# A change to a kernel

A Trainium2 kernel in Tile. Each change is traced through the code before it is run; then its result is given, and at the end why.

## The inputs

From the reference program:

~~~python
D_MODEL = 1024
BATCH = 1
SEQ = 1024
DEPTH = 1
N_MIXERS = 4
QBLOCK = 128
NORM_EPS = 1e-6
NEG_BIG = -1e30
F32 = jnp.float32
DA_HEADS = 8
DA_HEAD_DIM = 64
DA_IN_WIDTH = 3 * DA_HEADS * 2 * DA_HEAD_DIM
NSA_HEADS = 16
NSA_KV_GROUPS = 2
NSA_HEAD_DIM = 64
NSA_QBLOCK = 64
CMP_BLOCK = 32
CMP_STRIDE = 16
CMP_HIDDEN = 256
SEL_BLOCK = 64
N_SELECT = 8
WINDOW = 512
NSA_IN_WIDTH = NSA_HEADS * NSA_HEAD_DIM + 6 * NSA_KV_GROUPS * NSA_HEAD_DIM + 3 * NSA_HEADS
GDN_HEADS = 8
GDN_HEAD_DIM = 128
GDN_CHUNK = 64
GDN_IN_WIDTH = 4 * GDN_HEADS * GDN_HEAD_DIM + 2 * GDN_HEADS
CONV_WIDTH = 4
LRU_WIDTH = D_MODEL
LRU_BLOCKS = 4
LRU_C = 8.0
N_GROUPS = 4
EXPERTS_PER_GROUP = 4
N_EXPERTS = N_GROUPS * EXPERTS_PER_GROUP
TOP_K_IN_GROUP = 2
D_EXPERT = 512
kernel_name = 'hybrid_interleaved_diffattn_nsa_gdn_rglru_hmoe'
~~~

The reference program's inputs, by name, type and shape:

~~~text
x: float32 [1, 1024, 1024]
norm_mix: float32 [1, 1024]
norm_ffn: float32 [1, 1024]
da_w_in: float32 [1, 1024, 3072]
da_q_norm: float32 [1, 64]
da_k_norm: float32 [1, 64]
da_lambda_q1: float32 [1, 64]
da_lambda_k1: float32 [1, 64]
da_lambda_q2: float32 [1, 64]
da_lambda_k2: float32 [1, 64]
da_subln: float32 [1, 128]
da_w_out: float32 [1, 1024, 1024]
nsa_w_in: float32 [0, 1024, 1840]
nsa_q_norm: float32 [0, 64]
nsa_k_norm: float32 [0, 3, 64]
nsa_cmp_pos: float32 [0, 2, 32, 64]
nsa_cmp_w1: float32 [0, 2, 2048, 256]
nsa_cmp_w2: float32 [0, 2, 256, 64]
nsa_w_out: float32 [0, 1024, 1024]
gdn_w_in: float32 [0, 1024, 4112]
gdn_conv_w: float32 [0, 4, 3072]
gdn_a_log: float32 [0, 8]
gdn_dt_bias: float32 [0, 8]
gdn_out_norm: float32 [0, 128]
gdn_w_out: float32 [0, 1024, 1024]
lru_w_in: float32 [0, 1024, 2048]
lru_conv_w: float32 [0, 4, 1024]
lru_conv_b: float32 [0, 1024]
lru_w_a: float32 [0, 4, 256, 256]
lru_b_a: float32 [0, 1024]
lru_w_x: float32 [0, 4, 256, 256]
lru_b_x: float32 [0, 1024]
lru_lambda: float32 [0, 1024]
lru_w_out: float32 [0, 1024, 1024]
moe_w_group: float32 [1, 1024, 4]
moe_b_group: float32 [1, 4]
moe_w_router: float32 [1, 1024, 16]
moe_b_router: float32 [1, 16]
moe_w_gate: float32 [1, 16, 1024, 512]
moe_w_up: float32 [1, 16, 1024, 512]
moe_w_down: float32 [1, 16, 512, 1024]
~~~

## The kernel

This version passes the check below. Parts that the changes do not touch are left out, as marked.

~~~python
from contextlib import ExitStack
import concourse.bass as bass
import concourse.tile as tile
from concourse import mybir
from concourse._compat import with_exitstack
F32 = mybir.dt.float32
F32R = mybir.dt.float32r
BF = mybir.dt.bfloat16
I32 = mybir.dt.int32
AF = mybir.ActivationFunctionType
OP = mybir.AluOpType
AX = mybir.AxisListType
PSUM = bass.MemoryType.PSUM
DRAM = bass.MemoryType.DRAM
T = 1024
D = 1024
H = 8
NT = T // 128
NK = D // 128
LAMBDA_INIT = 0.2
EPS = 1e-6
NE = 16
FE = 512
CAP = 140
REM = CAP - 128
XW = D + NE
RSQRT_MAGIC = 0x5F3759DF
@with_exitstack
def trunk_layer_kernel(ctx, tc, a, out):
    nc = tc.nc
    vec, act, pool, pe, sp = nc.vector, nc.scalar, nc.gpsimd, nc.tensor, nc.sync
    ctx.enter_context(tc.manual_schedule())
    cst = ctx.enter_context(tc.tile_pool(name="cst", bufs=1))
    dram = ctx.enter_context(tc.tile_pool(name="dram", bufs=1, space=DRAM))
    def f(ap):
        return ap.bitcast(F32)
    uid = [0]
    def rsqrt(src, n, pl, tag, eng=None, bufs=2):
        eng = eng or pool
        t = pl.tile([128, 2, n], F32, name="rs_" + tag, bufs=bufs)
        y, u = t[:, 0], t[:, 1]
        eng.tensor_scalar(y.bitcast(I32), src.bitcast(I32), -0.5, float(RSQRT_MAGIC), op0=OP.mult, op1=OP.add)
        for _ in range(3):
            eng.tensor_mul(u, y, y)
            if eng is pool:
                eng.tensor_mul(u, u, src)
                eng.tensor_scalar(u, u, -0.5, 1.5, op0=OP.mult, op1=OP.add)
                eng.tensor_mul(y, y, u)
            else:
                eng.scalar_tensor_tensor(u, u, -0.5, src, op0=OP.mult, op1=OP.mult)
                eng.scalar_tensor_tensor(y, u, 1.5, y, op0=OP.add, op1=OP.mult)
        return y
    ident = cst.tile([128, 128], F32, name="ident")
    pool.memset(ident, 0.0)
    pool.affine_select(ident, ident, pattern=[[1, 128]], compare_op=OP.not_equal, fill=1.0,
                       base=0, channel_multiplier=-1)
    o_dram = dram.tile([H - 2, 128, T], F32, name="o_dram")
    xn_dram = dram.tile([T, XW], F32, name="xn_dram")
    xin = a["x"].rearrange("b (t p) d -> (b t) p d", p=128)
    w_in = a["da_w_in"].rearrange("o (c p) (s h e) -> p (o c) s h e", p=128, s=3, h=H)
    big = ctx.enter_context(tc.tile_pool(name="big", bufs=1))
    wp = ctx.enter_context(tc.tile_pool(name="wp", bufs=11))
    def big_tile(shape, dt, name, apart=False):
        return big.tile(shape, dt, name=name, tag="b8x" if apart else "b8", bufs=2 if apart else 6)
    def w_tile(shape, dt, name):
        return wp.tile(shape, dt, name=name, tag="w")
    rt = ctx.enter_context(tc.tile_pool(name="rt", bufs=1))
    wr = rt.tile([128, NK, 20], F32, name="wr")
    b20 = rt.tile([128, 20], F32, name="b20")
    gcol = rt.tile([128, NK], F32, name="gcol")
    ramp = rt.tile([128, 4], F32, name="ramp")
    before = rt.tile([128, 128], BF, name="before")
    ones = rt.tile([128, 128], BF, name="ones")
    slot1 = rt.tile([128, CAP], BF, name="slot1")
    tokp = rt.tile([128, NT, 4], BF, name="tokp")
    dump = rt.tile([128, 2], F32, name="dump")
    rmask = rt.tile([128, 4], F32, name="rmask")
    thr = rt.tile([128, 8], F32, name="thr")
    rank1 = rt.tile([128, NT, NE], F32, name="rank1")
    cnt1 = rt.tile([128, NE], F32, name="cnt1")
    ia = rt.tile([128, NE, 4], F32, name="ia")
    ir = rt.tile([128, 4, 4], F32, name="ir")
    gidx = rt.tile([128, NE + 4], I32, name="gidx")
    sidx = rt.tile([128, NE + 4], I32, name="sidx")
    nround = rt.tile([128, 1], I32, name="nround")
    def routing_constants():
# ... lines 87 to 95 left out
        pool.iota(ramp, pattern=[[-1, 4]], base=4, channel_multiplier=0, **imp)
        pool.iota(thr, pattern=[[CAP, 8]], base=CAP, channel_multiplier=0, **imp)
        pool.iota(slot1, pattern=[[1, CAP]], base=1, channel_multiplier=0, **imp)
        pool.iota(dump[:, 0:1], pattern=[[0, 1]], base=T, channel_multiplier=1, **imp)
        pool.iota(dump[:, 1:2], pattern=[[0, 1]], base=-T, channel_multiplier=-1, **imp)
        pool.memset(ones, 1.0)
        pool.affine_select(before, ones, pattern=[[1, 128]], compare_op=OP.is_gt, fill=0.0,
                           base=0, channel_multiplier=-1)
# ... lines 104 to 113 left out
    FIRST, REST = order[:2], (range(1, 4), range(5, NE))
    def index_masks(t):
        pm = w_tile([128, NE * CAP], BF, "pm")
        def main(e):
            vec.tensor_scalar(pm[:, e * 128:e * 128 + 128], slot1[:, :128], rank1[:, t, e:e + 1], None,
                              op0=OP.is_equal)
        def rem():
            vec.tensor_tensor(pm[:, NE * 128:].rearrange("p (b j s) -> p b j s", b=4, j=4),
                              slot1[:, None, None, 128:].to_broadcast([128, 4, 4, REM]),
                              rank1[:, t].rearrange("p (j b) -> p b j", b=4)[:, :, :, None].to_broadcast([128, 4, 4, REM]),
                              op=OP.is_equal)
        return pm, [lambda e=e: main(e) for e in FIRST] + [rem] + [lambda e=e: main(e) for r in REST for e in r]
    def index_add(t, pm, ps_pool, tag, first, part=None, bufs=1):
        ps = ps_pool.tile([128, NE + 4, 4], F32, name="ix", tag=tag, bufs=bufs)
        parts = {None: [range(NE)], 0: [range(e, e + 1) for e in FIRST], 1: REST}[part]
        for r in parts:
            for e in r:
                pe.matmul(ps[:, e], lhsT=pm[:, e * 128:e * 128 + 128], rhs=tokp[:, t], start=True, stop=True)
        if part != 1:
            for b in range(4):
                m = NE * 128 + b * 4 * REM
                pe.matmul(ps[:4 * REM, NE + b], lhsT=pm[:, m:m + 4 * REM], rhs=tokp[:, t], start=True, stop=True)
        if first:
            vec.tensor_copy(ia, ps[:, :NE])
            vec.tensor_copy(ir[:4 * REM], ps[:4 * REM, NE:])
            return
        for r in parts:
            es = slice(r[0], r[-1] + 1)
            vec.tensor_add(ia[:, es], ps[:, es], ia[:, es])
        if part != 1:
            vec.tensor_add(ir[:4 * REM], ps[:4 * REM, NE:], ir[:4 * REM])
    def gather_index(lo, hi):
        src, p = (ia[:, lo:hi], 128) if hi <= NE else (ir, 4 * REM)
        u = rt.tile([128, NE], F32, name="ixu", bufs=2)[:p, :hi - lo]
        vec.scalar_tensor_tensor(u, src[:p, :, 0], 128.0, src[:p, :, 1], op0=OP.mult, op1=OP.add)
        vec.tensor_copy(gidx[:p, lo:hi], u)
    def scatter_index():
        for p, lo, n, src in ((128, 0, NE, ia), (4 * REM, NE, 4, ir)):
            u = rt.tile([128, 2, NE], F32, name="ixs", bufs=2)
            tok, d = u[:p, 0, :n], u[:p, 1, :n]
            vec.scalar_tensor_tensor(tok, src[:p, :, 0], 128.0, src[:p, :, 1], op0=OP.mult, op1=OP.add)
            vec.tensor_scalar(d, src[:p, :, 2], dump[:p, 1:2], dump[:p, 0:1], op0=OP.mult, op1=OP.add)
            vec.tensor_add(sidx[:p, lo:lo + n], tok, d)
    hT = {}
    es_ps, es_att = ExitStack(), ExitStack()
    psS = es_ps.enter_context(tc.tile_pool(name="psS", bufs=2, space=PSUM))
    psQ = es_ps.enter_context(tc.tile_pool(name="psQ", bufs=1, space=PSUM))
    att = es_att.enter_context(tc.tile_pool(name="att", bufs=1))
    bias = att.tile([128, T], F32, name="bias")
# ... lines 163 to 166 left out
    W = {}
    WC = ((0, 3), (3, 6), (6, 8))
    def load_w(h):
        for j, (c0, c1) in enumerate(WC):
            if j < 2:
                r = w_tile([128, 3, 384], F32, "wraw")
            else:
                r = att.tile([128, 2, 384], F32, name="wraw2")
            for c in range(c0, c1):
                sp.dma_start(r[:, c - c0].rearrange("p (s e) -> p s e", s=3), w_in[:, c, :, h, :])
            W["r", h, j] = r
    def split_w(h, c):
        j = c // 3
        if c % 3 == 0:
            W["H", h, j] = w_tile([128, 3, 384], F32R, "wH")
            W["L", h, j] = w_tile([128, 3, 384], F32R, "wL")
        wh, wl, r = W["H", h, j][:, c % 3], W["L", h, j][:, c % 3], W["r", h, j][:, c % 3]
        g = gm[:, c:c + 1]
        act.activation(wh, r, AF.Copy, scale=g)
        vec.scalar_tensor_tensor(wl, r, g, f(wh), op0=OP.mult, op1=OP.subtract)
    xt, RX = {}, {}
    def load_x(t):
        xt[t] = w_tile([128, D], F32, "xraw")
        sp.dma_start(xt[t], xin[t])
    def norm_x(tiles, eng):
        n = len(tiles)
        ss = att.tile([128, 2], F32, name="ssx", bufs=2)[:, :n]
        for i, t in enumerate(tiles):
            sq = att.tile([128, D], F32, name="sqx", tag="pdT", bufs=2)
            act.activation(sq, xt[t], AF.Square, accum_out=ss[:, i:i + 1])
        eng.tensor_scalar(ss, ss, 1.0 / D, EPS, op0=OP.mult, op1=OP.add)
        r = rsqrt(ss, n, att, f"x{n}", eng, 8)
        for i, t in enumerate(tiles):
            RX[t] = r[:, i:i + 1]
    def transpose_x(t):
# ... lines 202 to 204 left out
        if t % 2 and t < 4:
            p8 = psS.tile([128, NK, 128], F32, name="tp8", tag="sc")
        for g in range(2):
            ps = p8[:, 4 * g:4 * g + 4] if t % 2 and t < 4 else psQ.tile([128, 4, 128], F32, name="tp", bufs=2)
# ... lines 209 to 212 left out
        for ps, hh, hl in both:
            act.activation(hh, ps, AF.Copy)
        for ps, hh, hl in both:
            vec.tensor_sub(hl, ps, f(hh))
    gm8 = att.tile([NK, 128], F32, name="gm8")
    sp.dma_start(gm8, a["norm_mix"].rearrange("o (c p) -> (o c) p", p=128))
    gm = att.tile([128, NK], F32, name="gm")
    gq = att.tile([128, 2], F32, name="gq")
    sub08 = cst.tile([128, 1], F32, name="sub08")
    nlam = cst.tile([128, 1], F32, name="nlam")
    AH, AL, KM, VV = {}, {}, {}, {}
    ALS = [att.tile([128, 2, 2, 128], F32R, name=f"AL{i}") for i in range(2)]
    for al in ALS:
        for c in range(2):
            other = slice(64 * (1 - c), 64 * (2 - c))
            vec.tensor_scalar(al[other, c], ident[other, None, :].to_broadcast([64, 2, 128]), 0.0, None, op0=OP.mult)
    QK, SS = {}, {}
    LEAD = 4
    def qkv(h, t, part):
        if part == 0:
            if h == 0 and t < LEAD and t % 2:
                qkv.ps = psQ.tile([128, 384], F32, name="qkv", tag="po", bufs=1)
            elif (8 * h + t >= LEAD and (t - LEAD) % NT in (0, 2)):
                qkv.ps = psS.tile([128, 384], F32, name="qkv", tag="sc")
            else:
                qkv.ps = psQ.tile([128, 384], F32, name="qkv", tag="qkv", bufs=1)
        ps = qkv.ps
        for c in range(4 * part, 4 * part + 4):
            for x, w in ((0, "H"), (0, "L"), (1, "H")):
                pe.matmul(ps, lhsT=hT[t][:, x, c], rhs=W[w, h, c // 3][:, c % 3],
                          start=(c == 0 and x == 0 and w == "H"), stop=(c == 7 and x == 1))
        if part == 1:
            rs = RX[t]
            if t % 2 == 0:
                QK[h, t // 2] = att.tile([128, 2, 4, 64], F32, name="qk", bufs=2)
                SS[h, t // 2] = att.tile([128, 2, 4], F32, name="ssq", bufs=2)
            qk = QK[h, t // 2][:, t % 2]
            act.activation(qk.rearrange("p a b -> p (a b)"), ps[:, :256], AF.Copy, scale=rs)
            v = att.tile([128, 2, 128], F32R, name="vHL", bufs=13)
            vb = att.tile([128, 128], BF, name="vb", bufs=13)
            VV[h, t] = v, vb
            act.activation(v[:, 0], ps[:, 256:], AF.Copy, scale=rs)
            vec.scalar_tensor_tensor(v[:, 1], ps[:, 256:], rs, f(v[:, 0]), op0=OP.mult, op1=OP.subtract)
            sq = att.tile([128, 4, 64], F32, name="sqk")
            act.activation(sq.rearrange("p a b -> p (a b)"), qk.rearrange("p a b -> p (a b)"), AF.Square)
            vec.tensor_reduce(SS[h, t // 2][:, t % 2], sq, axis=AX.X, op=OP.add)
            act.activation(vb, f(v[:, 0]), AF.Copy)
    QN = {}
    def qk_norm(h, p):
        ss = SS.pop((h, p)).rearrange("p a b -> p (a b)")
        pool.tensor_scalar(ss, ss, 1.0 / 64, EPS, op0=OP.mult, op1=OP.add)
        rs = rsqrt(ss, 8, att, "qk").rearrange("p (a b) -> p a b", a=2)
        qk = QK.pop((h, p))
        qn = att.tile([128, 2, 4, 64], F32, name="qn")
        QN[h, p] = qn
        for j in range(2):
            pool.tensor_mul(qn[:, j], qk[:, j], rs[:, j][:, :, None].to_broadcast([128, 4, 64]))
    def qk_transpose(h, p):
        qn = QN.pop((h, p))
        if p == 0:
            KM[h] = att.tile([128, 2, T], F32R, name="KM")
        ahp = att.tile([128, 2, 2, 128], F32R, name="AH", bufs=2)
        alp = ALS[p % 2]
        km = KM[h]
        q, k = (psQ.tile([128, 2, 128], F32, name="tp", bufs=2) for _ in range(2))
        for j in range(2):
            pe.transpose(k[:, j], qn[:, j, 2:4].rearrange("p a b -> p (a b)"), ident)
        for j in range(2):
            pe.transpose(q[:, j], qn[:, j, 0:2].rearrange("p a b -> p (a b)"), ident)
            t = 2 * p + j
            AH[h, t], AL[h, t] = ahp[:, :, j], alp[:, :, j]
        half = slice(0, 64), slice(64, 128)
        def kmt(part, c):
            return km[part, c, 2 * p * 128:(2 * p + 2) * 128].rearrange("p (j n) -> p j n", j=2)
        for c, (a, b) in enumerate((half, half[::-1])):
            act.activation(kmt(a, c), k[a], AF.Copy)
        for c, (a, b) in enumerate((half, half[::-1])):
            act.activation(ahp[a, c], q[a], AF.Copy, scale=gq[a, 0:1])
        for c, (a, b) in enumerate((half, half[::-1])):
            vec.tensor_sub(kmt(b, c), k[a], f(kmt(a, c)))
        for c, (a, b) in enumerate((half, half[::-1])):
            vec.scalar_tensor_tensor(alp[a, c], q[a], gq[a, 0:1], f(ahp[a, c]), op0=OP.mult, op1=OP.subtract)
            act.activation(ahp[b, c], f(ahp[a, c]), AF.Copy)
    S, SC, PDT, OU, SM = {}, {}, {}, {}, {}
    def scores(h, t):
# ... lines 298 to 300 left out
        st = [att.tile([128, T], F32, name=f"st{c}", bufs=2 - c) for c in range(2)]
        S[h, t] = st[0]
        if h not in SM:
            SM[h] = att.tile([128, NT, 4], F32, name="sm", bufs=2)
        sm = SM[h][:, t]
        nm = att.tile([128, 2], F32, name="nm", bufs=2)
        tiles = []
        for c in range(2):
            if n == 2 or c == 0:
                p2 = psS.tile([128, 2, 512], F32, name="sc")
            ps = p2 if n == 2 else p2[:, c:c + 1]
            tiles.append(ps)
            for k in range(n):
                ks = slice(k * wc, (k + 1) * wc)
                pe.matmul(ps[:, k, :wc], lhsT=AH[h, t][:, c], rhs=KM[h][:, c, ks], start=True, stop=False)
                pe.matmul(ps[:, k, :wc], lhsT=AL[h, t][:, c], rhs=KM[h][:, c, ks], start=False, stop=True)
        SC[h, t] = st, sm, nm, tiles, n, wc, w
    def biased(h, t, c):
        st, sm, nm, tiles, n, wc, w = SC[h, t]
        sv = st[c][:, :w].rearrange("p (n w) -> p n w", n=n)
        bv = bias[:, T - w:].rearrange("p (n w) -> p n w", n=n)
        vec.tensor_tensor_reduce(sv, tiles[c][:, :n, :wc], bv, -1.0, 3e38, OP.add, OP.min, nm[:, c:c + 1])
    def expo(h, t, c):
        st, sm, nm, tiles, n, wc, w = SC[h, t]
        act.activation(st[c][:, :w], st[c][:, :w], AF.Exp, scale=-1.0, bias=nm[:, c:c + 1],
                       accum_out=sm[:, c:c + 1])
    def combine(h, t):
        st, sm, nm, tiles, n, wc, w = SC.pop((h, t))
        vec.reciprocal(sm[:, 2:3], sm[:, 1:2])
        vec.scalar_tensor_tensor(sm[:, 3:4], sm[:, 0:1], nlam, sm[:, 2:3], op0=OP.mult, op1=OP.mult)
        vec.scalar_tensor_tensor(st[0][:, :w], st[1][:, :w], sm[:, 3:4], st[0][:, :w],
                                 op0=OP.mult, op1=OP.add)
    def pd_transpose(h, t):
        st = S.pop((h, t))
        ph = att.tile([128, NT, 128], F32R, name="pdH", tag="pdT", bufs=2)
        pl = att.tile([128, NT, 128], BF, name="pdL", bufs=2)
        PDT[h, t] = ph, pl
        for g in range(0, t + 1, 4):
            n = min(4, t + 1 - g)
            ps = psQ.tile([128, 4, 128], F32, name="tp", tag="po" if t < 4 else "tp", bufs=1 if t < 4 else 2)
            for k in range(n):
                pe.transpose(ps[:, k], st[:, (g + k) * 128:(g + k + 1) * 128], ident)
            act.activation(ph[:, g:g + n], ps[:, :n], AF.Copy)
            vec.tensor_sub(pl[:, g:g + n], ps[:, :n], f(ph[:, g:g + n]))
    def pv(h, t):
        if h not in OU:
            OU[h] = {}, att.tile([128, NT], F32, name="sso", bufs=2)
        ou, sso = OU[h]
        if t % 4 == 0:
            ou[t // 4] = att.tile([128, 4, 128], F32, name="ou", bufs=3)
        ph, pl = PDT.pop((h, t))
        ps = psQ.tile([128, 2, 128], F32, name="po", bufs=1)
# ... lines 353 to 363 left out
        o = ou[t // 4][:, t % 4]
        vec.tensor_reduce(o, ps.rearrange("p a b -> p b a"), axis=AX.X, op=OP.add)
        sq = att.tile([128, 128], F32, name="sqo")
        act.activation(sq, o, AF.Square, accum_out=sso[:, t:t + 1])
    ON = {}
    def o_norm(h):
        ou, sso = OU[h]
        sm = SM.pop(h)
        e = att.tile([128, 2, NT], F32, name="epso")
        pool.tensor_mul(e[:, 0], sm[:, :, 0], sm[:, :, 0])
        pool.tensor_scalar(e[:, 0], e[:, 0], EPS, None, op0=OP.mult)
        pool.tensor_scalar(e[:, 1], sso, 1.0 / 128, None, op0=OP.mult)
        pool.tensor_add(e[:, 0], e[:, 0], e[:, 1])
        r = rsqrt(e[:, 0], NT, att, "o")
        for g in range(2):
            pool.tensor_mul(ou[g], ou[g], r[:, 4 * g:4 * g + 4, None].to_broadcast([128, 4, 128]))
    def o_transpose(h):
        ou, sso = OU.pop(h)
        oT = att.tile([128, T], F32, name="oT")
        for g in range(2):
            ps = psQ.tile([128, 4, 128], F32, name="tp", bufs=2)
            for k in range(4):
                pe.transpose(ps[:, k], ou[g][:, k], ident)
            act.activation(oT[:, 512 * g:512 * g + 512], ps.rearrange("p a b -> p (a b)"), AF.Copy,
                           scale=sub08)
        ON[h] = oT
        if h < H - 2:
            sp.dma_start(o_dram[h], oT)
# ... lines 392 to 394 left out
    def load_gain():
        R["gain"] = w_tile([128, D], F32, "gffn")
        g = a["norm_ffn"]
        sp.dma_start(R["gain"], bass.AP(tensor=g.tensor, offset=g.offset, ap=[[0, 128], [1, D]]))
    def load_wout(k):
        wo["r", k] = w_tile([128, 2, 512], F32, "woraw")
        c, d = 2 * (k % 4), 512 * (k // 4)
        sp.dma_start(wo["r", k], w_out[:, c:c + 2, d:d + 512])
    def split_wout(k):
        wo[k] = big_tile([128, 2, 2, 512], F32R, "wo", k < 2)
        r = wo.pop(("r", k))
        act.activation(wo[k][:, 0], r, AF.Copy)
        (pool if k == NK - 1 else vec).tensor_sub(wo[k][:, 1], r, f(wo[k][:, 0]))
    def load_o(t):
        ORAW[t] = att.tile([128, H - 2, 128], F32, name="oraw")
        sp.dma_start(ORAW[t], o_view[:, :H - 2, t * 128:(t + 1) * 128])
    def load_res(t):
        xr[t] = w_tile([128, D], F32, "xres")
        sp.dma_start(xr[t], xin[t])
    def prep_o(t):
        oh = w_tile([128, H, 128], F32R, "oH")
        r = ORAW.pop(t)
        ol = w_tile([128, H, 128], F32R, "oL")
        for dst, src in ((slice(0, H - 2), r), (slice(H - 2, H - 1), ON[H - 2][:, None, t * 128:(t + 1) * 128])):
            act.activation(oh[:, dst], src, AF.Copy)
            vec.tensor_sub(ol[:, dst], src, f(oh[:, dst]))
        ot[t] = oh, ol
    def o_norm1(t):
        ou, sso = OU[H - 1]
        s0 = SM[H - 1][:, t, 0:1]
        e = att.tile([128, 2], F32, name="eps1", bufs=2)
        pool.tensor_mul(e[:, 0:1], s0, s0)
        pool.tensor_scalar(e[:, 0:1], e[:, 0:1], EPS, None, op0=OP.mult)
        pool.tensor_scalar(e[:, 1:2], sso[:, t:t + 1], 1.0 / 128, None, op0=OP.mult)
        pool.tensor_add(e[:, 0:1], e[:, 0:1], e[:, 1:2])
        r = rsqrt(e[:, 0:1], 1, att, "o1")
        o = ou[t // 4][:, t % 4]
        pool.tensor_scalar(o, o, r, None, op0=OP.mult)
    def o_transpose1(t):
        ou, sso = OU[H - 1]
        oh, ol = ot[t]
        ps = psQ.tile([128, 4, 128], F32, name="tp", bufs=2)
        pe.transpose(ps[:, 0], ou[t // 4][:, t % 4], ident)
        act.activation(oh[:, H - 1], ps[:, 0], AF.Copy, scale=sub08)
        vec.scalar_tensor_tensor(ol[:, H - 1], ps[:, 0], sub08, f(oh[:, H - 1]),
                                 op0=OP.mult, op1=OP.subtract)
    def out_proj(t, half, c0=0, c1=NK):
        if c0 == 0:
            if t < 4 or half == 0:
                out_proj.ps = psQ.tile([128, 512], F32, name="op", tag="qkv", bufs=1)
            else:
                out_proj.ps = psS.tile([128, 512], F32, name="op", tag="sc")
        ps = out_proj.ps
        oh, ol = ot[t]
        hs = slice(512 * half, 512 * half + 512)
        for c in range(c0, c1):
            for o, w in ((oh, 0), (oh, 1), (ol, 0)):
# ... lines 452 to 455 left out
    R = {}
    def square(t, half=None):
        if t not in R:
            R[t] = w_tile([128, XW], F32, "xn"), rt.tile([128, 2], F32, name="ss2", bufs=2)
        xn, ss = R[t]
        cs, k = (slice(0, D), 0) if half is None else (slice(512 * half, 512 * half + 512), half)
        junk = xn[:, cs] if half is None else R["T", t][0][:, 4:].rearrange("p a b -> p (a b)")
        act.activation(junk, xr[t][:, cs], AF.Square, accum_out=ss[:, k:k + 1])
    def residual(t):
        ot.pop(t)
        x2 = xr[t]
        sp.dma_start(out[t * 128:(t + 1) * 128], x2)
        if t == 0:
            sp.dma_start(out[T:], x2)
        square(t)
        xn, ss = R[t]
        pool.tensor_scalar(ss[:, 0:1], ss[:, 0:1], 1.0 / D, EPS, op0=OP.mult, op1=OP.add)
        R[t] = xn, rsqrt(ss[:, 0:1], 1, rt, "x2")
    def times_gain(t, x, q):
        pool.tensor_mul(R[t][0][:, :D].rearrange("p (c q) -> p c q", q=128)[:, :, q], x[:, :, q],
                        R["gain"].rearrange("p (q c) -> p c q", c=NK)[:, :, q])
    def route_x(t, halves=(0, 1)):
        if 0 in halves:
            if t < 5:
                xT = att.tile([128, NK, 128], F32, name="x2T", tag="pdT", bufs=2)
            else:
                xT = w_tile([128, NK, 128], F32, "x2T")
            R["T", t] = xT, psS.tile([128, NK, 128], F32, name="tp8", tag="sc")
        xT, ps = R["T", t]
        for k in range(4 * halves[0], 4 * halves[-1] + 4):
            pe.transpose(ps[:, k], xr[t][:, k * 128:(k + 1) * 128], ident)
        for g in halves:
            act.activation(xT[:, 4 * g:4 * g + 4], ps[:, 4 * g:4 * g + 4], AF.Copy)
    def logits(t, c0=0, c1=NK):
        if c0 == 0:
            R["l", t] = psQ.tile([128, 32], F32, name="lg", tag="tp", bufs=2)
        for c in range(c0, c1):
            pe.matmul(R["l", t][:, :20], lhsT=R["T", t][0][:, c], rhs=wr[:, c], start=(c == 0), stop=(c == NK - 1))
    fill = []
    class Interleaved:
        def __getattr__(self, name):
            def call(*args, **kw):
                r = getattr(nc.vector, name)(*args, **kw)
                if fill:
                    fill.pop(0)()
                return r
            return call
    def flush():
        while fill:
            fill.pop(0)()
    def route(t):
        if t >= 0:
            logits(t)
            route_b(t)
        flush()
    iv = Interleaved()
    def first_of(eq, name):
        w = rt.tile([128, 5], F32, name=name, bufs=2)
        iv.tensor_tensor_reduce(w[:, :4], eq, ramp, 1.0, 0.0, OP.mult, OP.max, w[:, 4:5])
        iv.tensor_scalar(w[:, :4], w[:, :4], w[:, 4:5], None, op0=OP.is_equal)
        return w[:, :4]
    def route_b(t, between=None):
        xn, rs = R[t]
        x2, ps = xr.pop(t), R.pop(("l", t))
        R.pop(("T", t))
        lg = rt.tile([128, 20], F32, name="lg", bufs=2)
        iv.scalar_tensor_tensor(lg, ps[:, :20], rs, b20, op0=OP.mult, op1=OP.add)
        if t < NT - 1:
            act.activation(xn[:, :D].rearrange("p (c q) -> p q c", q=128), x2.rearrange("p (q c) -> p q c", c=NK),
                           AF.Copy, scale=rs)
            times_gain(t, xn[:, :D].rearrange("p (c q) -> p c q", q=128), slice(0, 128))
        else:
            act.activation(xn[:, :D], xn[:, :D], AF.Copy, scale=rs)
            sp.dma_start(xn_dram[t * 128:(t + 1) * 128, :D], xn[:, :D])
            between()
        l16 = lg[:, 4:].rearrange("p (g e) -> p g e", g=4)
        s = rt.tile([128, 8], F32, name="rs", bufs=2)
        e4 = rt.tile([128, 4], F32, name="e4", bufs=2)
        eq = rt.tile([128, 4], F32, name="eq", bufs=2)
        m = rt.tile([128, 4, 4], F32, name="mx4", bufs=2)
        k = rt.tile([128, 4, 4, 4], F32, name="k16", bufs=2)
        o1, o2, l2, c = (k[:, i] for i in range(4))
        sel = rt.tile([128, 4, 4], BF, name="sel", bufs=2)
        rampb = ramp[:, None, :].to_broadcast([128, 4, 4])
        def wide(x):
            return x[:, :, None].to_broadcast([128, 4, 4])
        iv.tensor_reduce(s[:, 0:1], lg[:, :4], axis=AX.X, op=OP.max, negate=True)
        iv.tensor_reduce(m[:, 0], l16, axis=AX.X, op=OP.max)
        act.activation(e4, lg[:, :4], AF.Exp, bias=s[:, 0:1], accum_out=s[:, 1:2])
        iv.tensor_scalar(eq, lg[:, :4], s[:, 0:1], 0.0, op0=OP.add, op1=OP.is_equal)
        iv.tensor_tensor(o1, l16, wide(m[:, 0]), op=OP.is_equal)
        og = first_of(eq, "og")
        iv.tensor_mul(o1, o1, rampb)
        iv.tensor_reduce(m[:, 1], o1, axis=AX.X, op=OP.max)
        iv.tensor_tensor(o1, o1, wide(m[:, 1]), op=OP.is_equal)
        iv.scalar_tensor_tensor(l2, o1, -1e30, l16, op0=OP.mult, op1=OP.add)
        iv.tensor_reduce(m[:, 2], l2, axis=AX.X, op=OP.max)
        iv.tensor_tensor(o2, l2, wide(m[:, 2]), op=OP.is_equal)
        iv.tensor_sub(m[:, 3], m[:, 2], m[:, 0])
        iv.tensor_mul(o2, o2, rampb)
        iv.tensor_tensor_reduce(e4, og, m[:, 3], 1.0, 0.0, OP.mult, OP.add, s[:, 3:4])
        iv.tensor_reduce(m[:, 1], o2, axis=AX.X, op=OP.max)
        act.activation(s[:, 4:5], s[:, 3:4], AF.Exp)
        iv.reciprocal(s[:, 2:3], s[:, 1:2])
# ... lines 560 to 574 left out
    def route_r(t):
        sv = R.pop(t)
        ps = psQ.tile([128, 32], F32, name="rk", tag="tp", bufs=2)
        pe.matmul(ps[:, :16], lhsT=before, rhs=sv, start=True, stop=True)
        pe.matmul(ps[:, 16:], lhsT=ones, rhs=sv, start=True, stop=True)
        r = rt.tile([128, NE], F32, name="rk1", bufs=2)
        vec.tensor_add(r, ps[:, :16], cnt1)
        vec.tensor_mul(rank1[:, t], r, sv)
        vec.tensor_add(cnt1, ps[:, 16:], cnt1)
        R["pm", t], todo = index_masks(t)
        fill.extend(todo)
    def route_i(t, part=None, tag="po"):
        index_add(t, R["pm", t], psQ, tag, t == 0, part, 2 if tag == "tp" else 1)
    def load_params():
        load_params.lqk = lqk = w_tile([128, 4, 64], F32, "lqk")
        with nc.allow_non_contiguous_dma(reason="small vectors"):
            for i, n in enumerate(("da_lambda_q1", "da_lambda_k1", "da_lambda_q2", "da_lambda_k2")):
                sp.dma_start(lqk[:, i], bass.AP(tensor=a[n].tensor, offset=a[n].offset, ap=[[0, 128], [1, 64]]))
            for i, n in enumerate(("da_q_norm", "da_k_norm")):
                for s in range(2):
                    sp.dma_start(gq[64 * s:64 * s + 64, i:i + 1], a[n].rearrange("o d -> d o"))
            sp.dma_start(sub08, a["da_subln"].rearrange("o d -> d o"))
    def lambda_and_gains():
        ld = att.tile([128, 2], F32, name="ld")
        lqk = load_params.lqk
        lj = w_tile([128, 64], F32, "lj")
        for i in range(2):
            vec.tensor_tensor_reduce(lj, lqk[:, 2 * i], lqk[:, 2 * i + 1], 1.0, 0.0, OP.mult, OP.add, ld[:, i:i + 1])
        act.activation(ld, ld, AF.Exp)
        vec.scalar_tensor_tensor(nlam, ld[:, 1:2], -LAMBDA_INIT, ld[:, 0:1], op0=OP.add, op1=OP.subtract)
        vec.scalar_tensor_tensor(gq[:, 0:1], gq[:, 0:1], 0.125, gq[:, 1:2], op0=OP.mult, op1=OP.mult)
        vec.tensor_scalar(sub08, sub08, 1.0 - LAMBDA_INIT, None, op0=OP.mult)
# ... lines 607 to 612 left out
    ps = psQ.tile([128, 4, 128], F32, name="tp", bufs=2)
# ... lines 614 to 621 left out
    def on(f_, g, *args):
        if 0 <= g < NT * H:
            f_(g // NT, g % NT, *args)
    def on1(f_, t, *args):
        if 0 <= t < NT:
            f_(t, *args)
    E0, LATE = NT * H - LEAD, 5
    def more_tokens(q):
        if q + 2 < NT:
            transpose_x(q + 2)
            for tiles in {1: [(4, 5)], 3: [(6, 7)]}.get(q, ()):
                norm_x(tiles, pool)
            if q + 5 < NT:
                load_x(q + 5)
    def crossings(g, h, t):
        if g % 2 and 0 <= g + 1 < NT * H:
            qk_transpose((g + 1) // NT, (g + 1) % NT // 2)
        if t == 4 and 0 < h < H - 1:
            o_transpose(h - 1)
# ... lines 641 to 740 left out
    def last(start):
# ... lines 742 to 756 left out
        x2 = xr[t].rearrange("p (q c) -> p c q", c=NK)
        times_gain(t, x2, slice(0, 64))
        route_i(t - 2)
        start(2)
# ... lines 761 to 766 left out
        x_sum = xr[t]
        times_gain(t, x2, slice(64, 128))
        vec.scalar_tensor_tensor(ss[:, 1:2], ss[:, 1:2], 1.0 / D, ss[:, 0:1], op0=OP.mult, op1=OP.add)
        R[t] = xn, rsqrt(ss[:, 1:2], 1, rt, "x2", vec)
# ... lines 771 to 785 left out
        gather_index(NE, NE + 4)
        start(6)
        warm = psS.tile([128, 512], F32, name="warm", tag="sc")
        for _ in range(9):
            pe.matmul(warm, lhsT=before, rhs=ones[:, None, :].to_broadcast([128, 4, 128]), start=True, stop=True)
        for do in rest:
            do()
        route_i(t - 1, 1)
        flush()
        def other_experts(ps_pool):
            index_add(t, R["pm", t], ps_pool, "gu", False, 1, 3)
            for r in REST:
                gather_index(r[0], r[-1] + 1)
            scatter_index()
        es_ps.close()
        return other_experts
    late(LATE)
    prep_o(LATE + 2)
    o_transpose1(LATE + 2)
    es_att.close()
    wg = a["moe_w_gate"].rearrange("o e (p c) f -> p (o e) c f", p=128)
    wu = a["moe_w_up"].rearrange("o e (p c) f -> p (o e) c f", p=128)
    wd = a["moe_w_down"].rearrange("o e (c p) d -> p (o e) c d", p=128)
    def moe_round(index):
        with ExitStack() as es:
            mo = es.enter_context(tc.tile_pool(name="mo", bufs=1))
            tiles = [(0, 0), (0, 1)]
            for n in range(NE - 1):
                tiles += [(n, 2), (n, 3), (n + 1, 0), (n + 1, 1), (n, 4), (n, 5)]
            tiles[-2:-2] = [(NE - 1, 2), (NE - 1, 3)]
            tiles += [(NE - 1, 4), (NE - 1, 5)]
            LA, NR = 4, 8
            raw, full, WH, WL, X, Y, HX, XR, YR = {}, {}, {}, {}, {}, {}, {}, {}, {}
            def load(g, queue=sp):
                if g >= len(tiles):
                    return
                n, k = tiles[g]
                e = order[n]
                src = wd[:, e, :, 512 * (k - 4):512 * (k - 4) + 512] if k >= 4 else \
                    (wg, wu)[k // 2][:, e, 4 * (k % 2):4 * (k % 2) + 4]
                if g == NR - 1:
                    raw[g] = [w_tile([128, 2, 512], F32, "raw") for _ in range(2)]
                    for i, r in enumerate(raw[g]):
                        sp.dma_start(r, src[:, 2 * i:2 * i + 2])
                    return
                if (g - (g >= NR)) % (NR - 1) < 5:
                    r = mo.tile([128, 4, 512], F32, name="raw", bufs=5)
                else:
                    r = big_tile([128, 4, 512], F32, "raw", True)
                queue.dma_start(r, src)
                raw[g] = r[:, :2], r[:, 2:]
                full[g] = r
            def split_h(g):
                if g < len(tiles):
                    WH[g] = big_tile([128, 4, 512], F32R, "mH")
                    if g in full:
                        act.activation(WH[g], full[g], AF.Copy)
                        return
                    for i, r in enumerate(raw[g]):
                        act.activation(WH[g][:, 2 * i:2 * i + 2], r, AF.Copy)
            def split_l(g):
                if g < len(tiles):
                    for i, eng in enumerate((pool, vec)):
                        split_half(g, i, eng)
            def split_half(g, i, eng):
                if i == 0:
                    WL[g] = mo.tile([128, 4, 512], BF, name="mL", bufs=4)
                cs = slice(2 * i, 2 * i + 2)
                eng.tensor_sub(WL[g][:, cs], raw[g][i], f(WH[g])[:, cs])
            def gather(n):
                e = order[n]
                x = w_tile([128, XW], F32, "xg")
                pool.indirect_dma_start(out=x, out_offset=None, in_=xn_dram[:, :],
                                        in_offset=bass.IndirectOffsetOnAxis(ap=gidx[:, e:e + 1], axis=0))
                X["g", n] = x
            def gather_rem(b):
                x = w_tile([128, XW], F32, "xgr")
                pool.indirect_dma_start(out=x[:4 * REM], out_offset=None, in_=xn_dram[:, :],
                                        in_offset=bass.IndirectOffsetOnAxis(ap=gidx[:4 * REM, NE + b:NE + b + 1], axis=0))
                X["gr", b] = x
            def xpose_rem(b):
                x = X["gr", b]
                if b == 0:
                    p = ps.tile([128, NK, 4 * REM], F32, name="tp0", tag="gu", bufs=3)
                else:
                    p = ps.tile([128, NK, 4 * REM], F32, name="tp", bufs=2)
                for c in range(NK):
                    pe.transpose(p[:, c], x[:4 * REM, c * 128:(c + 1) * 128], ident[:4 * REM, :4 * REM])
                xr = mo.tile([128, NK, 4 * REM], F32, name="xr")
                act.activation(xr, p, AF.Copy)
                cr = mo.tile([128, 5], F32, name="cr", bufs=2)
                vec.tensor_tensor_reduce(cr[:4 * REM, :4], x[:4 * REM, D + b::4], rmask[:4 * REM], 1.0, 0.0,
                                         OP.mult, OP.add, cr[:4 * REM, 4:5])
                XR[b] = xr, cr
            def xpose(n):
                x = X["g", n]
                xT = mo.tile([128, NK, 2, CAP], F32R, name="xT", bufs=2)
                xb = mo.tile([128, NK, CAP], BF, name="xb", bufs=2)
                tp = []
                for g in range(2):
                    tp.append(ps.tile([128, 4, 128], F32, name="tp", bufs=2))
                    for k in range(4):
                        c = 4 * g + k
                        pe.transpose(tp[g][:, k], x[:, c * 128:(c + 1) * 128], ident)
                def main():
                    for g in range(2):
                        gs = slice(4 * g, 4 * g + 4)
                        act.activation(xT[:, gs, 0, :128], tp[g], AF.Copy)
                        vec.tensor_sub(xT[:, gs, 1, :128], tp[g], f(xT[:, gs, 0, :128]))
                def rem():
                    b, j = divmod(n, 4)
                    r = XR[b][0][:, :, REM * j:REM * j + REM]
                    act.activation(xT[:, :, 0, 128:], r, AF.Copy)
                    vec.tensor_sub(xT[:, :, 1, 128:], r, f(xT[:, :, 0, 128:]))
                    vec.tensor_copy(xb, f(xT[:, :, 0]))
                    X["T", n] = xT, xb
                return main, rem
            def products(g, res, rhs, rb, c0, nc_):
                wh, wl = WH.pop(g), WL.pop(g)
                def high(i, c, stop=False):
                    pe.matmul(res[i // 2][:, i % 2, :2 * CAP], lhsT=wh[:, c - c0, 128 * i:128 * i + 128],
                              rhs=rhs[:, c].rearrange("p a b -> p (a b)"),
                              start=(c == 0), stop=stop, skip_group_check=True)
                def low(i, c, stop=False):
                    pe.matmul(res[i // 2][:, i % 2, :CAP], lhsT=wl[:, c - c0, 128 * i:128 * i + 128], rhs=rb[:, c],
                              start=False, stop=stop, skip_group_check=True)
                last = c0 + 4 == nc_
                for i in range(2):
                    for c in range(c0, c0 + 4):
                        high(i, c)
                for i in range(2, 4):
                    high(i, c0)
                for i in range(4):
                    for c in range(c0, c0 + 4):
                        low(i, c, last and i < 2 and c == nc_ - 1)
                for i in range(2, 4):
                    for c in range(c0 + 1, c0 + 4):
                        high(i, c, c == nc_ - 1)
            def results():
                return [ps.tile([128, 2, 512], F32, name="gu", bufs=3) for _ in range(2)]
            def sums(res):
                return [p[:, :, :2 * CAP].rearrange("p i (h n) -> p i n h", h=2) for p in res]
            pos, done_h, done_l = [0], [LA + 1], [LA]
            def prepare(g):
                lead = LA - (3 * g >= 2 * len(tiles))
                def high(to):
                    while done_h[0] <= to:
                        split_h(done_h[0])
                        done_h[0] += 1
                high(g + lead)
                while done_l[0] <= g + lead:
                    split_l(done_l[0])
                    load(done_l[0] + NR)
                    done_l[0] += 1
                if g % 6 != 1:
                    high(g + lead + 1)
            def half(res, rhs, rb, c0, nc_, behind=None):
                g = pos[0]
                pos[0] += 1
                products(g, res, rhs, rb, c0, nc_)
                if behind:
                    behind()
                prepare(g)
            GT = {}
            def gate(n, behind=None):
                def silu():
                    GT[n] = []
                    for p in sums(res):
                        gt = mo.tile([128, 2, CAP], F32, name="gt", bufs=2)
                        vec.tensor_reduce(gt, p, axis=AX.X, op=OP.add)
                        act.activation(gt, gt, AF.Silu)
                        GT[n].append(gt)
                xT, xb = X["T", n]
                res = results()
                half(res, xT, xb, 0, NK, behind)
                half(res, xT, xb, 4, NK, silu)
            def up(n, first, second):
                def hidden():
                    if b:
                        b()
                    HX[n] = hx, hb = w_tile([128, 4, 2, CAP], F32R, "hx"), mo.tile([128, 4, CAP], BF, name="hb", bufs=2)
                    for i, p in enumerate(sums(res)):
                        ut = mo.tile([128, 2, CAP], F32, name="ut", bufs=2)
                        qs = slice(2 * i, 2 * i + 2)
                        vec.tensor_reduce(ut, p, axis=AX.X, op=OP.add)
                        vec.tensor_mul(ut, GT[n][i], ut)
                        act.activation(hx[:, qs, 0], ut, AF.Copy)
                        vec.tensor_sub(hx[:, qs, 1], ut, f(hx[:, qs, 0]))
                        vec.tensor_copy(hb[:, qs], f(hx[:, qs, 0]))
                xT, xb = X["T", n]
                res = results()
                a_ = first() if first else ()
                half(res, xT, xb, 0, NK, lambda: [do() for do in a_])
                b = second() if second else None
                half(res, xT, xb, 4, NK, hidden)
            def down(n, q, first=None):
                def out_():
                    if a_:
                        a_()
                    for i, p in enumerate(sums(res)):
                        vec.tensor_reduce(Y[n][:, 4 * q + 2 * i:4 * q + 2 * i + 2], p, axis=AX.X, op=OP.add)
                if q == 0:
                    Y[n] = w_tile([128, NK, CAP], F32, "yT")
                res = results()
                a_ = first() if first else None
                half(res, *HX[n], 0, 4, out_)
            def finish(n):
                b, j = divmod(n, 4)
                y = Y.pop(n)
                if j == 0:
                    YR[b] = mo.tile([128, NK, 4, REM], F32, name="yr", bufs=2)
                pool.tensor_copy(YR[b][:, :, j], y[:, :, 128:])
                return add(lambda c: y[:, c, :128], 128, order[n], X["g", n][:, D + order[n]:D + order[n] + 1])
            def finish_rem(b):
                yr = YR.pop(b)
                return add(lambda c: yr[:, c].rearrange("p a b -> p (a b)"), 4 * REM, NE + b, XR[b][1][:4 * REM, 4:5])
            def add(part, m, col, cw):
                tp = []
                for g in range(2):
                    tp.append(ps.tile([128, 4, 128], F32, name="tp", bufs=2))
                    for k in range(4):
                        pe.transpose(tp[g][:m, k], part(4 * g + k), ident)
                def rest():
                    yo = w_tile([128, D], F32, "yo")
                    for g in range(2):
                        act.activation(yo[:m, 512 * g:512 * g + 512], tp[g][:m].rearrange("p a b -> p (a b)"), AF.Copy,
                                       scale=cw)
                    pool.indirect_dma_start(out=out[:, :], out_offset=bass.IndirectOffsetOnAxis(ap=sidx[:m, col:col + 1], axis=0),
                                            in_=yo[:m], in_offset=None, compute_op=OP.add)
                return rest
            def start(part):
                if part == 0:
                    split_h(0)
                    for g in range(5, NR):
                        load(g)
                elif part == 1:
                    split_half(0, 0, pool)
                elif part == 2:
                    split_half(0, 1, vec)
                elif part == 3:
                    split_h(1)
                    split_half(1, 0, pool)
                    split_half(1, 1, pool)
                elif part == 4:
                    load(0 + NR)
                elif part == 5:
                    for g in range(2, 5):
                        split_h(g)
                else:
                    gather(0)
                    gather_rem(0)
                    gather(1)
            for g in range(5):
                load(g)
            rest = index(start)
            split_half(2, 0, pool)
            split_half(3, 0, pool)
            ps = es.enter_context(tc.tile_pool(name="psm", bufs=1, space=PSUM))
            main, rem = xpose(0)
            main()
            load(1 + NR, act)
            xpose_rem(0)
            warm = ps.tile([128, 128], F32, name="warm", tag="gu", bufs=3)
            for _ in range(12):
                pe.matmul(warm, lhsT=before, rhs=ones, start=True, stop=True)
            rem()
            for g in (2, 3):
                split_half(g, 1, vec)
                load(g + NR)
            def after(n):
                if n in (5, 9, NE - 2):
                    finish_rem((n - 1) // 4 - 1)()
                if n % 4 == 2 and n + 2 < NE:
                    xpose_rem(n // 4 + 1)
            gate(0, lambda: rest(ps) if rest else None)
            for n in range(NE - 1):
                if n + 2 < NE:
                    gather(n + 2)
                    if n % 4 == 1 and n + 3 < NE:
                        gather_rem((n + 3) // 4)
                up(n, lambda: xpose(n + 1), (lambda: finish(n - 1)) if n else None)
                gate(n + 1)
                if n == NE - 2:
                    up(NE - 1, None, None)
                down(n, 0)
                after(n)
                down(n, 1)
            n = NE - 1
            down(n, 0, lambda: finish(n - 1))
            down(n, 1)
            finish(n)()
            finish_rem(n // 4)()
    def general_rounds():
        mx = rt.tile([128, 10], F32, name="mx")
        vec.tensor_reduce(mx[:, 0:1], cnt1, axis=AX.X, op=OP.max)
        vec.tensor_scalar(mx[:, 1:9], thr, 1.0, mx[:, 0:1], op0=OP.add, op1=OP.is_lt)
        vec.tensor_reduce(mx[:, 9:10], mx[:, 1:9], axis=AX.X, op=OP.add)
        vec.tensor_copy(nround, mx[:, 9:10])
        n = nc.values_load(nround[0:1, 0:1], min_val=0, max_val=8)
        with tc.For_i(0, n):
            vec.tensor_scalar(rank1, rank1, -float(CAP), None, op0=OP.add)
            moe_round(next_index)
    def next_index(start):
        with tc.tile_pool(name="psi", bufs=1, space=PSUM) as psi:
            for t in range(NT):
                pm, todo = index_masks(t)
                for do in todo:
                    do()
                index_add(t, pm, psi, "ix", t == 0)
        gather_index(0, NE)
        gather_index(NE, NE + 4)
        scatter_index()
        for part in range(7):
            start(part)
    def first_index(start):
        for e in range(LATE + 1, NT - 1):
            late(e)
        return last(start)
    moe_round(first_index)
    general_rounds()
_INS = ["x", "norm_mix", "norm_ffn", "da_w_in", "da_q_norm", "da_k_norm", "da_lambda_q1", "da_lambda_k1",
        "da_lambda_q2", "da_lambda_k2", "da_subln", "da_w_out", "moe_w_group", "moe_b_group", "moe_w_router",
        "moe_b_router", "moe_w_gate", "moe_w_up", "moe_w_down"]
def kernel(**inputs):
    import numpy as _np
    import concourse.bacc as _bacc
    from concourse.bass_utils import run_bass_kernel_spmd as _run
    nc = _bacc.Bacc("TRN2", target_bir_lowering=False, num_devices=1)
    arrays, aps = {}, {}
    for name in _INS:
        v = _np.ascontiguousarray(inputs[name])
        arrays[f"in_{name}_dram"] = v
        aps[name] = nc.dram_tensor(f"in_{name}_dram", v.shape, mybir.dt.from_np(v.dtype), kind="ExternalInput").ap()
    out = nc.dram_tensor("out_0_dram", (T + 128, D), F32, kind="ExternalOutput").ap()
    with tile.TileContext(nc) as tc:
        trunk_layer_kernel(tc, aps, out)
    r = _run(nc, [arrays], core_ids=[0])
    return r.results[0]["out_0_dram"][:T].reshape(1, T, D)
~~~

## The check

Each version is built for the chip and then run in the instruction-level simulator with its race detector on. The run must end, and the outputs must be finite and agree with the reference within bounds. A version can fail by a data race, a semaphore race, a deadlock, NaN or inf, wrong values, a read of memory that it has not written, or a refusal by the build. The simulator fills memory that was never written with NaN and refuses most reads of bytes that still belong to an earlier tile. Tile gives a tile its slot at its first write; tiles of one tag take their slots in the order in which the code first writes them, while other ready work may be reordered; a deadlock over slots is found when the kernel is built.

## Change 1, to the kernel above

~~~diff
--- before.py
+++ after.py
@@ -845,13 +845,12 @@
                         act.activation(WH[g][:, 2 * i:2 * i + 2], r, AF.Copy)
             def split_l(g):
                 if g < len(tiles):
-                    for i, eng in enumerate((pool, vec)):
-                        split_half(g, i, eng)
-            def split_half(g, i, eng):
-                if i == 0:
                     WL[g] = mo.tile([128, 4, 512], BF, name="mL", bufs=4)
-                cs = slice(2 * i, 2 * i + 2)
-                eng.tensor_sub(WL[g][:, cs], raw[g][i], f(WH[g])[:, cs])
+                    if g in full:
+                        vec.tensor_sub(WL[g], full[g], f(WH[g]))
+                        return
+                    for i, r in enumerate(raw[g]):
+                        vec.tensor_sub(WL[g][:, 2 * i:2 * i + 2], r, f(WH[g])[:, 2 * i:2 * i + 2])
             def gather(n):
                 e = order[n]
                 x = w_tile([128, XW], F32, "xg")
@@ -970,8 +969,8 @@
                         vec.tensor_reduce(ut, p, axis=AX.X, op=OP.add)
                         vec.tensor_mul(ut, GT[n][i], ut)
                         act.activation(hx[:, qs, 0], ut, AF.Copy)
+                        act.activation(hb[:, qs], f(hx[:, qs, 0]), AF.Copy)
                         vec.tensor_sub(hx[:, qs, 1], ut, f(hx[:, qs, 0]))
-                        vec.tensor_copy(hb[:, qs], f(hx[:, qs, 0]))
                 xT, xb = X["T", n]
                 res = results()
                 a_ = first() if first else ()
@@ -983,7 +982,9 @@
                     if a_:
                         a_()
                     for i, p in enumerate(sums(res)):
-                        vec.tensor_reduce(Y[n][:, 4 * q + 2 * i:4 * q + 2 * i + 2], p, axis=AX.X, op=OP.add)
+                        yl = mo.tile([128, 2, CAP], F32, name="yl", tag="ut", bufs=2)
+                        act.activation(yl, p[:, :, :, 1], AF.Copy)
+                        vec.tensor_add(Y[n][:, 4 * q + 2 * i:4 * q + 2 * i + 2], p[:, :, :, 0], yl)
                 if q == 0:
                     Y[n] = w_tile([128, NK, CAP], F32, "yT")
                 res = results()
@@ -994,7 +995,7 @@
                 y = Y.pop(n)
                 if j == 0:
                     YR[b] = mo.tile([128, NK, 4, REM], F32, name="yr", bufs=2)
-                pool.tensor_copy(YR[b][:, :, j], y[:, :, 128:])
+                act.activation(YR[b][:, :, j], y[:, :, 128:], AF.Copy)
                 return add(lambda c: y[:, c, :128], 128, order[n], X["g", n][:, D + order[n]:D + order[n] + 1])
             def finish_rem(b):
                 yr = YR.pop(b)
@@ -1018,14 +1019,10 @@
                     split_h(0)
                     for g in range(5, NR):
                         load(g)
-                elif part == 1:
-                    split_half(0, 0, pool)
                 elif part == 2:
-                    split_half(0, 1, vec)
+                    split_l(0)
                 elif part == 3:
                     split_h(1)
-                    split_half(1, 0, pool)
-                    split_half(1, 1, pool)
                 elif part == 4:
                     load(0 + NR)
                 elif part == 5:
@@ -1038,8 +1035,7 @@
             for g in range(5):
                 load(g)
             rest = index(start)
-            split_half(2, 0, pool)
-            split_half(3, 0, pool)
+            split_l(1)
             ps = es.enter_context(tc.tile_pool(name="psm", bufs=1, space=PSUM))
             main, rem = xpose(0)
             main()
@@ -1050,7 +1046,7 @@
                 pe.matmul(warm, lhsT=before, rhs=ones, start=True, stop=True)
             rem()
             for g in (2, 3):
-                split_half(g, 1, vec)
+                split_l(g)
                 load(g + NR)
             def after(n):
                 if n in (5, 9, NE - 2):
~~~

### Trace

1. The diff in order.
 - `split_l`: creates `WL[g]` itself (tag "mL", 4 slots) and subtracts on `vec`, whole tile from `full[g]`, or two halves from `raw[g]`. `split_half` is deleted.
 - `hidden`: the `hb` copy moves from `vec` to `act`, before `hx[:, qs, 1]`.
 - `out_`: new tile `yl` (tag "ut", 2 slots), an `act` copy of the second PSUM half, a `vec` add of the first half.
 - `finish`: the `YR` copy moves from `pool` to `act`.
 - `start`: the branch `elif part == 1` is deleted; part 2 becomes `split_l(0)`; part 3 keeps only `split_h(1)`.
 - After `index(start)`: `split_l(1)` replaces the two `split_half` calls.
 - The loop over `(2, 3)`: `split_l(g)` replaces `split_half(g, 1, vec)`.

2. `split_l` operands. For g=0, `full[0]` is the `raw` tile [128, 4, 512], `WH[0]` is [128, 4, 512] and `WL[0]` is [128, 4, 512] BF. For g=7, `load` returns before `full[g] = r`, so `raw[7]` is two [128, 2, 512] tiles and the loop covers slices 0:2 and 2:4. All are SBUF tiles starting at partition 0, so the two inputs share a start quadrant. Shapes agree.

3. Are raw slots released before their reload? Tiles 0 to 4 hold the five `raw` slots; g=8 gives (8-1)%7=0, so `load(8)` takes tile 0's slot. Its readers are `split_h(0)` (part 0) and `split_l(0)` (part 2), both before part 4. `load(9)` follows `split_l(1)`; `load(10)` and `load(11)` follow `split_l(2)` and `split_l(3)` in the same loop. In a middle trip `prepare` calls `split_l(done_l[0])` before `load(done_l[0] + NR)`. Every release comes earlier in the code than the reuse.

4. "mL" slots. `WL[0]` to `WL[3]` fill four. `WL[4]` is created in `prepare(0)`, after `products(0, ...)` has read `WL[0]`. At the tail `lead` falls to 3, which asks for fewer. No wait points forward.

5. `hidden`. `act` writes `hx[:, qs, 0]`, then reads it for `hb`; Tile places the semaphores for both. `hb` is bfloat16 in SBUF, which ScalarE may write. `products` reads `HX[n]` only in `down(n, ...)`. Closed.

6. `out_`. `sums` gives [128, 2, 140, 2], so `p[:, :, :, 1]` is [128, 2, 140], columns 140 to 279 of each bank, and `yl` has that shape. `vec.tensor_add` has one PSUM input and one SBUF input; the Trainium skill's PSUM page allows one PSUM tensor input per VectorE instruction, so this is legal. Could `act` and `vec` read one bank at once? The add consumes `yl`, written by that `act` read, which orders the pair; for i=1 the tile's second bank is used, and Tile serializes same-bank pairs within a tensor. `yl` shares "ut" with a tile of equal size; each `ut` user is issued before the next tile of the tag. No space grows.

7. `finish`. `YR[b][:, :, j]` is [128, 8, 12], and so is `y[:, :, 128:]`. All later readers are PE transposes in `finish_rem`. Closed.

8. `start`, run by hand for each part. Part 0: `split_h(0)` and loads. Part 2: `split_l(0)`. Part 3: `split_h(1)`. Part 4: `load(8)`. Part 5: `split_h(2..4)`. Part 6 reaches `else`: `gather(0)`, `gather_rem(0)`, `gather(1)`. What does part 1 reach now? No branch tests for 1, so it too falls to `else`. It no longer does a split and does not do nothing: it issues the three indirect DMAs.

9. Is `start(1)` called? In `next_index`, `for part in range(7): start(part)` calls it, but after `gather_index`, so the indices exist there and the gathers are merely repeated. In `last`, lines are left out; only `start(2)` and `start(6)` are printed. The passing code settles this: its part 2 ran `split_half(0, 1, vec)`, which uses `WL[0]`, and `WL[g]` was made only when `i == 0`, which for g=0 only part 1 did. Without `start(1)` before `start(2)` the old version would have stopped with a missing key. So `last` calls `start(1)` before the printed `start(2)`, and no hunk touches `last`.

10. Who has written `gidx` by then? `gather` reads `gidx[:, e:e + 1]` as row offsets for `xn_dram`. The only writer is `vec.tensor_copy(gidx[:p, lo:hi], u)` in `gather_index`. Just before `start(2)` stands `route_i(t - 2)`, and `route_i(t - 1, 1)` comes after `start(6)`, so `ia` is still missing tokens at that point. The remainder columns are made by `gather_index(NE, NE + 4)`, printed directly before `start(6)`, after `start(2)`; `gather_rem(0)` reads column 16 of `gidx`. No printed line writes that column earlier, and an early write would hold incomplete sums. The read meets bytes of `gidx` that were never written.

11. `xn_dram` too: token block 7 is stored only by `route_b` for the last t, and the early gather would read it unwritten if an index named one of its rows. The three early tiles also take "w" slots ahead of their time (11 slots). Whether that alone blocks a later first write depends on left-out lines of `last`, so a slot deadlock stays possible but unproved. `X["g", 0]` is later overwritten by part 6, so the early data itself would not be used; the early reads are the fault.

12. Weighing: the arithmetic moves in steps 2 to 7 close. The deleted `part == 1` branch sends that call into `else`, where gathers take their offsets from an index tile not yet filled. That follows from the printed lines on every schedule, since the first round always runs. A slot deadlock at build is the second possibility. The forecast is a read of never-written memory.

Verdict before the run: it reads memory that it has not written, or goes out of bounds (chance of passing: 5 in 100).

### Result

The version read memory that it had not written, or went out of bounds.

~~~text
RuntimeError: Attempt to read data for sbuf tensor gidx_93 (id: 22) accessed memory that's uninitialized
~~~

## Trying a fix

Steps 8 to 10 found this: the message's sbuf tensor `gidx_93` (id 22) is the index tile `gidx`, read uninitialized by the gathers that part 1 reaches through `else`. The repair must reserve those gathers for part 6 and leave part 1 empty; testing the number does both.

~~~diff
--- before.py
+++ after.py
@@ -1029,5 +1029,5 @@
                     for g in range(2, 5):
                         split_h(g)
-                else:
+                elif part == 6:
                     gather(0)
                     gather_rem(0)
~~~

Part 1 now issues nothing, in both `last` and `next_index`, and the gathers run once, at part 6, after `gather_index`. The split of tile 0 stays in part 2, ahead of `load(8)`. No tile or byte is added, and the early claims on "w" slots vanish. The remaining risk is a second fault in the work moved to `vec` and `act`, hidden because the run stopped early; the printed order of those writes and releases shows no cycle. Chance of passing: 85 in 100.

The patched version passed the check.

The run confirms that the patch cures the fault: the three gathers are issued only at part 6, and part 1 issues nothing. It adds no order and undoes no line of the change. The moved copies and subtractions passed together with it, none tested alone, and the patched version was not run on a chip. That `last` calls part 1 is derived in step 9, not printed. No second place needs mending.

## Why change 1 failed

The rule comes from the code: the row offsets of an indirect DMA must be written before the gather reads them. Before the change, the branch for part 1 kept that call away from the final `else`, so in the first round the gathers waited for the `start(6)` that follows `gather_index`. A chip could also be harmed: the DMA would take row numbers from whatever SBUF holds, and the Trainium skill's page on debugging hangs lists invalid DMA addresses as a cause of aborts (not run).

The trace in hindsight. Steps 8 to 10 decided it. Step 9 rested on left-out lines, but derived the call from `WL[g]` being made only at `i == 0`.

Step 6 is false in "for i=1 the tile's second bank is used": `results` returns two PSUM tiles of two banks each, each `p` covers both banks of its tile, and i=1 is the second tile. Its finding stands, since each add still waits for the `act` read of its own tile.

Step 3 is false in "Every release comes earlier in the code than the reuse": `load(15)`, called in `prepare(3)`, takes the slot of tile 8, whose `split_h(8)` and `split_l(8)` come later in the code, the latter in `prepare(4)`. The kernel before the change has the same order, and the load only waits for splits that do not need tile 15.

Step 11's "`xn_dram` too" rests partly on left-out lines, and its slot doubt was left open; the failing run shows that the build finished, so no slot deadlock stopped it. The patched version has neither risk, because part 1 issues no gather there.

To carry over. When a branch of an if/elif chain that ends in a bare `else` is deleted, list the values still passed in and check what the `else` does, and reads, at that earlier call.
